# A change to a kernel

A Trainium2 kernel in Tile for eight cores. Each change is traced through the code before it is run; then its result is given, and at the end why.

## The inputs

From the reference program:

~~~python
D_MODEL = 1024
BATCH = 1
SEQ = 256
DEPTH = 2
GRID_W = 64
CTX_LEN = 256
N_EVEN = (DEPTH + 1) // 2
N_ODD = DEPTH // 2
MLA_HEADS = 8
MLA_NOPE = 64
MLA_ROPE = 32
MLA_V = 64
Q_LORA = 256
KV_LORA = 128
Q_BLOCK = 128
POOL_WINDOWS = (2, 4, 8, 16)
POOL_GROUP = 128
POOL_WIDTH = POOL_GROUP * len(POOL_WINDOWS)
RET_HEADS = 8
RET_DK = 128
RET_DV = 256
RET_CHUNK = 128
RET_QK_W = RET_HEADS * RET_DK
RET_V_W = RET_HEADS * RET_DV
D_FF = 4 * D_MODEL
ROPE_BASE = 10000.0
EPS = 1e-6
EVEN_IN = Q_LORA + KV_LORA + MLA_ROPE + POOL_WIDTH
EVEN_MIX = MLA_HEADS * MLA_V + POOL_WIDTH
ODD_IN = 2 * RET_QK_W + 2 * RET_V_W
ODD_MIX = RET_V_W
kernel_name = 'hybrid_mla_pool_retention_dit'
_drawn_inputs = setup_float32
def setup_float32(seed: int = 0) -> dict:
    key = jax.random.key(0)
    keys = jax.random.split(key, 22)
    def nrm(i, shape, scale=1.0):
        return jax.random.normal(keys[i], shape, jnp.float32) * scale
    def gain(i, shape):
        return 1.0 + nrm(i, shape, 0.02)
    D = D_MODEL
    return {
        'x': nrm(0, (BATCH, SEQ, D)),
        'c': nrm(1, (BATCH, D)),
        'ctx': nrm(2, (BATCH, CTX_LEN, D)),
        'c_ctx': nrm(3, (D,)),
        'w_ada': nrm(4, (DEPTH, D, 6 * D), 0.5 * D ** -0.5),
        'b_ada': nrm(5, (DEPTH, 6 * D), 0.02),
        'g_mix_pre': gain(6, (DEPTH, D)),
        'g_mix_post': gain(7, (DEPTH, D)),
        'g_ffn_pre': gain(8, (DEPTH, D)),
        'g_ffn_post': gain(9, (DEPTH, D)),
        'w_ffn_in': nrm(10, (DEPTH, D, D_FF), D ** -0.5),
        'w_ffn_out': nrm(11, (DEPTH, D_FF, D), D_FF ** -0.5),
        'w_in_even': nrm(12, (N_EVEN, D, EVEN_IN), D ** -0.5),
        'g_q_lora': gain(13, (N_EVEN, Q_LORA)),
        'g_kv_lora': gain(14, (N_EVEN, KV_LORA)),
        'w_uq': nrm(15, (N_EVEN, Q_LORA, MLA_HEADS * (MLA_NOPE + MLA_ROPE)), Q_LORA ** -0.5),
        'w_ukv': nrm(16, (N_EVEN, KV_LORA, MLA_HEADS * (MLA_NOPE + MLA_V)), KV_LORA ** -0.5),
        'w_pool': nrm(17, (N_EVEN, len(POOL_WINDOWS), POOL_GROUP, POOL_GROUP), POOL_GROUP ** -0.5),
        'pool_scale': gain(18, (N_EVEN, POOL_WIDTH)),
        'w_out_even': nrm(19, (N_EVEN, EVEN_MIX, D), EVEN_MIX ** -0.5),
        'w_in_odd': nrm(20, (N_ODD, D, ODD_IN), D ** -0.5),
        'w_out_odd': nrm(21, (N_ODD, ODD_MIX, D), ODD_MIX ** -0.5),
    }
def setup_float32(seed=0):
    import zlib
    import numpy as np
    out = dict(_drawn_inputs(seed))
    spreads = {}
    factors = {'g_mix_pre': 4.609,
     'g_mix_post': 6.765,
     'g_ffn_pre': 6.223,
     'g_ffn_post': 6.592,
     'g_q_lora': 8.0,
     'g_kv_lora': 8.0,
     'pool_scale': 8.0}
    for name, (base, spread) in spreads.items():
        noise = np.random.default_rng([zlib.crc32(name.encode()), seed]).standard_normal(out[name].shape)
        drawn = base * np.exp(spread * noise) if base else spread * noise
        out[name] = jnp.asarray(drawn.astype(out[name].dtype))
    for name, factor in factors.items():
        out[name] = (out[name] * factor).astype(out[name].dtype)
    return out
def setup_inputs():
    return {k: jnp.asarray(v).astype(jnp.bfloat16) for k, v in setup_float32(0).items()}
~~~

## The kernel

This version passes the check below.

~~~python
from contextlib import ExitStack
import ml_dtypes
import numpy as np
import concourse.bass as bass
from concourse import mybir
FP = mybir.dt.float32
BF = mybir.dt.bfloat16
ACT = mybir.ActivationFunctionType
ALU = mybir.AluOpType
AX = mybir.AxisListType
MESH = ("core_a", "core_b", "hbm")
GROUPS = [list(range(8))]
NP_BF = ml_dtypes.bfloat16
T = 32
TH = T // 2
EPS = 1e-6
def input_shard_spec():
    return {
        "x": (None, MESH, None),
        "ctx": (None, MESH, None),
        "c": (None, MESH),
        "c_ctx": (MESH,),
        "w_ada": (None, MESH, None),
        "w_ffn_in": (None, None, MESH),
        "w_ffn_out": (None, MESH, None),
        "w_out_odd": (None, MESH, None),
        "pool_scale": (None, MESH),
    }
def _angles(dim, n):
    half = dim // 2
    quarter = half // 2
    freqs = np.float32(10000.0) ** (-np.arange(0, half, 2, dtype=np.float32) / np.float32(half))
    tok = np.arange(n)
    pos = [(tok // 64).astype(np.float32), (tok % 64).astype(np.float32)]
    ang = np.concatenate([np.tile(p[:, None] * freqs[None, :], (1, 2)) for p in pos], axis=1)
    sign = np.tile(np.concatenate([-np.ones(quarter), np.ones(quarter)]), 2)
    return ang.astype(np.float64), sign
def _partner(dim):
    quarter = dim // 4
    return np.arange(dim) ^ quarter
def _tables():
    t = {}
    scale = (64 + 32) ** -0.5
    ang, sign = _angles(32, 256)
    cos, sin = np.cos(ang).T, (np.sin(ang) * sign).T
    tq = np.zeros((128, 512))
    tq[:64] = scale
    tq[64:96, :256] = cos * scale
    tq[96:, :256] = sin * scale
    tq[64:96, 256:] = scale
    swap = _partner(32)
    tkr = np.zeros((8, 128, 128))
    for r in range(8):
        own = slice(r * T, (r + 1) * T)
        tkr[r, :32, :T] = cos[:, own]
        tkr[r, :32, T:64] = 1.0
        tkr[r, :32, 64:64 + T] = sin[swap][:, own]
    dup = np.zeros((128, 128))
    for j in range(32):
        for dst in (64, 96):
            dup[j, dst + j] = 1.0
            dup[32 + j, dst + swap[j]] = 1.0
    t["ident"] = np.eye(128)
    band = np.zeros((8, 128, 2, 256))
    for r in range(8):
        w = (2, 4, 8, 16)[r // 2]
        m = np.zeros((256, 256))
        for o in range(256):
            lo, hi = max(o - w // 2, 0), min(o + w - w // 2, 256)
            m[lo:hi, o] += 1.0 / (hi - lo)
            m[o, o] -= 1.0
        band[r] = m.reshape(2, 128, 256).transpose(1, 0, 2)
    every = lambda a: np.broadcast_to(a, (8,) + a.shape)
    t["even"] = np.concatenate([tkr, every(dup), every(tq), band.reshape(8, 128, 512)], axis=2)
    ang, sign = _angles(128, 256)
    swap = _partner(128)
    rope = np.concatenate([np.cos(ang).T, (np.sin(ang) * sign).T[swap]], axis=1)
    perm = np.zeros((128, 128))
    perm[np.arange(128), swap] = 1.0
    logs = np.log1p(-np.exp2(-5.0 - np.arange(8, dtype=np.float64)))
    dec = np.zeros((8, 128, 4, 256))
    n = np.arange(256)
    for h in range(8):
        gf, gb = logs[h], logs[7 - h]
        l = np.arange(256)
        ctx = np.exp((n[None, :] + 1 + 255 - l[:, None]) * gf) + np.exp((256 - n[None, :] + l[:, None]) * gb)
        d = n[None, :] - l[:, None]
        lat = np.where(d >= 0, np.exp(np.maximum(d, 0) * gf), np.exp(np.maximum(-d, 0) * gb))
        full = np.concatenate([ctx, lat], axis=0) * 128 ** -0.5
        halves = full.reshape(4, 128, 8, 2, T // 2).transpose(1, 0, 3, 2, 4)
        dec[h] = halves.reshape(128, 4, 256)
    t["odd"] = np.concatenate([every(rope), every(perm), dec.reshape(8, 128, 1024)], axis=2)
    return {k: np.ascontiguousarray(v).astype(NP_BF) for k, v in t.items()}
def kernel(tc, ins, outs):
    nc = tc.nc
    V, S, P, SP, G = nc.vector, nc.scalar, nc.tensor, nc.sync, nc.gpsimd
    tab = {k: nc.inline_tensor(v, name=f"tab_{k}") for k, v in _tables().items()}
    pid = SP.partition_id()
    ET = mybir.EngineType
    SYNC = mybir.DependencyInfo(mybir.DependencyClass.Sync, mybir.DependencyReason.DATA)
    with ExitStack() as es:
        sb = es.enter_context(tc.sbuf_pool(name="sb", bufs=1))
        wk = es.enter_context(tc.sbuf_pool(name="wk", bufs=2))
        ps = es.enter_context(tc.psum_pool(name="ps", bufs=1))
        def tile(shape, dt, name):
            return sb.tile(shape, dt, name=name)
        def big(shape, dt=FP):
            return ps.tile(shape, dt, name="big", tag="big", bufs=6)
        def stat(shape, dt=FP):
            return ps.tile(shape, dt, name="stat", tag="stat", bufs=1)
        gate_on = [None]
        def load(t, src, eng=SP):
            i = eng.dma_start(out=t, in_=src)
            if gate_on[0] is not None:
                tc.add_manual_dep(i.ins, gate_on[0].ins.name, SYNC, reason="load window")
            return i
        HPART = {n: ((0, 2), (2, 8)) for n in ("h0lat", "h0ctx", "h1lat", "h1ctx")}
        HPART["h1ctx"] = ((0, 2), (2, 5), (5, 8))
        HPART.update({n: ((0, 4), (4, 8)) for n in ("h2a", "h2b")})
        WIDTH = {n: TH for n in ("y1a", "y1b", "h2a", "h2b", "f1a", "f1b")}
        width = lambda n: WIDTH.get(n, T)
        YPART = {n: ((0, 4), (4, 6), (6, 8)) for n in ("f0lat", "f1a", "f1b")}
        YPART.update({n: ((0, 4), (4, 8)) for n in ("y1a", "y1b")})
        YPART["f0ctx"] = ((0, 4), (4, 6), (6, 7), (7, 8))
        bufs = {}
        def dest(name, shape, dt=BF):
            bufs[name] = tile(shape, dt, "r_" + name)
        dest("modA", [128, 8, 32], FP)
        dest("modB", [128, 8, 16], FP)
        dest("modF", [128, 8, 32], FP)
        dest("modC", [128, 8, 48], FP)
        dest("modD", [128, 8, 32], FP)
        dest("modE", [128, 8, 32], FP)
        dest("lora0", [128, 8, 128])
        dest("lora1", [128, 8, 64])
        dest("lora2", [128, 8, 64])
        dest("pool", [128, 8, 64])
        dest("y0lat", [128, 8, T])
        dest("y0ctx", [128, 8, T])
        for n, parts in list(HPART.items()) + list(YPART.items()):
            for i, (k0, k1) in enumerate(parts):
                dest(n + str(i), [128, 8, (k1 - k0) * width(n)])
        dest("fin", [128, 8, 512])
        for g in range(2):
            for j in range(4):
                o = 64 * g + 32 * (j // 2)
                bufs[f"fin{g}{j}"] = bufs["fin"][o:o + TH, :, 256 * (j % 2):256 * (j % 2) + 256]
        fin = bufs.pop("fin")
        names = list(bufs)
        cc = es.enter_context(
            tc.collective(replica_groups=GROUPS, shared_outs=[bufs[n][:] for n in names], sems=len(names))
        )
        sems = dict(zip(names, cc.sems))
        es.enter_context(tc.manual_schedule(engines={ET.PE, ET.Activation, ET.DVE, ET.SP, ET.Pool}))
        def gather(name, src):
            inc = cc.remote_dma_broadcast_einops(bufs[name][:], src, remote_sem=sems[name], repeat="R p f -> S p R f")
            cc.wait_inc(sems[name], inc, acquire=[bufs[name][:]])
        def alltoall(name, src):
            inc = cc.remote_dma_broadcast_einops(bufs[name][:], src, remote_sem=sems[name], rearrange="R p S f -> S p R f")
            cc.wait_inc(sems[name], inc, acquire=[bufs[name][:]])
        cpair = tile([128, 2], BF, "cpair")
        vec2 = tile([67, 128], BF, "vec2")
        vec1 = tile([96, 128], BF, "vec1")
        xin = tile([64, 1024], BF, "xin")
        ident = tile([128, 128], BF, "ident")
        load(cpair[:, 0:1], ins["c"][0].unsqueeze(1), S)
        load(cpair[:, 1:2], ins["c_ctx"][:].unsqueeze(1), S)
        S.preload_act_table_set("natural_log_exp_and_others")
        wada = [sb.tile([128, 6144], BF, name="wada0", tag="wada0"), None]
        load(wada[0][:, 0:2048], ins["w_ada"][0, :, 0:2048])
        load(xin[0:T, :], ins["x"][0])
        load(ident[:], tab["ident"][:, :])
        load(xin[T:64, :], ins["ctx"][0])
        win = sb.tile([128, 8, 928], BF, name="win", tag="win")
        wsrc = ins["w_in_even"][0].rearrange("(k p) n -> p k n", p=128)
        load(win[:, 0:4, 0:512], wsrc[:, 0:4, 0:512])
        load(win[:, 4:6, 0:512], wsrc[:, 4:6, 0:512])
        for i, g in enumerate(("g_mix_pre", "g_mix_post", "g_ffn_pre", "g_ffn_post")):
            load(vec2[16 * i:16 * i + 16, :], ins[g][:, :].rearrange("l (k p) -> (l k) p", p=128), G)
        load(vec2[64:66, :], ins["g_q_lora"][0].rearrange("(k p) -> k p", p=128), G)
        load(vec2[66:67, :], ins["g_kv_lora"][0:1, :], G)
        load(vec1[:], ins["b_ada"][:, :].rearrange("l (c p) -> (l c) p", p=128), S)
        eps = tile([128, 1], FP, "eps")
        V.memset(eps[:], EPS)
        ones = {}
        for n in (1024, 256, 128):
            ones[n] = tile([128, 128], BF, f"ones{n}")
            V.memset(ones[n][:], 1.0 / n)
        blank = tile([128, 512], BF, "blank")
        V.memset(blank[:], 0.0)
        lk = tile([128, T, 2, 2], BF, "lk")
        V.memset(lk[:], 0.0)
        lq = [tile([128, T, 2], BF, f"lq{s}") for s in range(2)]
        vv = tile([128, 4, 128], BF, "vv")
        V.memset(vv[:, :, 64:128], 0.0)
        pw = tile([128, 2, 2, 128], BF, "pw")
        V.memset(pw[:, :, :, 0:64], 0.0)
        wk2 = tile([128, 128], BF, "wk2")
        V.memset(wk2[:, 64:128], 0.0)
        psc_b = tile([128, 1], BF, "psc_b")
        V.memset(psc_b[0:64, :], 1.0)
        pwarm = ps.tile([128, 512], FP, name="pwarm", tag="pwarm", bufs=1)
        def warm(n, w=512):
            for _ in range(n):
                P.matmul(pwarm[:, 0:w], lhsT=blank[:, 0:128], rhs=blank[:, 0:w], start=True, stop=True)
        def rstd(dst, src_ps):
            lg = wk.tile([128, dst.free_size()], FP, name="lg", tag="lg%d" % dst.free_size())
            S.activation(lg[:], src_ps, ACT.Ln, bias=eps[:], scale=1.0)
            S.activation(dst, lg[:], ACT.Exp, scale=-0.5)
        warm(7)
        cond = tile([128, 2], BF, "cond")
        ce = tile([128, 2], FP, "ce")
        S.activation(ce[:], cpair[:], ACT.Exp, scale=-1.0)
        V.tensor_scalar_add(ce[:], ce[:], 1.0)
        V.reciprocal(ce[:], ce[:])
        V.tensor_mul(cond[:], ce[:], cpair[:])
        modT = [tile([128, 48, 2], FP, f"modT{l}") for l in range(2)]
        bT = tile([128, 96], FP, "bT")
        def ada_part(name, parts, eng=None, send=True):
            n = sum(c1 - c0 for _, c0, c1 in parts)
            pm = big([128, n, 2])
            o = 0
            for l, c0, c1 in parts:
                for c in range(c0, c1):
                    P.matmul(pm[:, o, :], lhsT=wada[l][:, c * 128:(c + 1) * 128], rhs=cond[:], start=True, stop=True)
                    o += 1
            src = tile([128, n * 2], FP, "s_" + name)
            i = (eng.copy if eng else V.tensor_copy)(src[:], pm[:].rearrange("p c s -> p (c s)"))
            if send:
                gather(name, src[:])
                return i
            return lambda: gather(name, src[:])
        def ada_sum(name, parts):
            o = 0
            for l, c0, c1 in parts:
                m = modT[l][:, c0:c1, :]
                n = c1 - c0
                V.tensor_reduce(out=m.rearrange("p c s -> p (c s)"), in_=bufs[name][:, :, 2 * o:2 * (o + n)].rearrange("p r f -> p f r"), axis=AX.X, op=ALU.add)
                V.tensor_add(m, m, bT[:, 48 * l + c0:48 * l + c1].unsqueeze(2).to_broadcast([128, n, 2]))
                o += n
        def gain1(l, v, gi, name):
            a = name if not isinstance(name, str) else tile([128, 8, 2], FP, name)
            V.scalar_tensor_tensor(out=a[:], in0=modT[l][:, 8 * v:8 * v + 8, :], scalar=1.0,
                                   in1=gT(gi, l).unsqueeze(2).to_broadcast([128, 8, 2]), op0=ALU.add, op1=ALU.mult)
            return a
        def gate(l, v, gi, name):
            a = tile([128, 8, 2], FP, name)
            V.tensor_mul(a[:], modT[l][:, 8 * v:8 * v + 8, :], gT(gi, l).unsqueeze(2).to_broadcast([128, 8, 2]))
            return a
        PF = [(0, 24, 40)]
        PA, PB, PC, PD, PE = [(0, 0, 16)], [(0, 16, 24)], [(0, 40, 48), (1, 0, 16)], [(1, 16, 32)], [(1, 32, 48)]
        gate_on[0] = ada_part("modA", PA)
        load(win[:, 6:8, 0:512], wsrc[:, 6:8, 0:512])
        even = tile([128, 1280], BF, "even")
        tabe = lambda a, b: tab["even"][bass.ds(pid, 1), :, a:b].rearrange("a p f -> (a p) f")
        load(even[:, 0:128], tabe(0, 128))
        load(win[:, :, 512:928], wsrc[:, :, 512:928])
        load(even[:, 128:768], tabe(128, 768))
        tkr, dup, tq = even[:, 0:128], even[:, 128:256], even[:, 256:768]
        band = even[:, 768:1280].rearrange("p (c f) -> p c f", c=2)
        wq = tile([128, 2, 96], BF, "wq")
        load(wq[:], ins["w_uq"][0, :, bass.ds(pid * 96, 96)].rearrange("(k p) n -> p k n", p=128))
        wkv = tile([128, 128], BF, "wkv")
        load(wkv[:], ins["w_ukv"][0, :, bass.ds(pid * 128, 128)])
        load(even[:, 768:1280], tabe(768, 1280))
        wpool = tile([128, 64], BF, "wpool")
        load(wpool[:], ins["w_pool"][0, bass.ds(pid // 2, 1), :, bass.ds((pid % 2) * 64, 64)].rearrange("a p f -> (a p) f"))
        load(wada[0][:, 2048:3072], ins["w_ada"][0, :, 2048:3072])
        px = big([128, 8, 64], BF)
        for k in range(8):
            P.transpose(px[:, k, :], xin[:, k * 128:(k + 1) * 128], ident[0:64, 0:64])
        res = [tile([128, 8, T], FP, f"res{s}") for s in range(2)]
        sqx = tile([128, 8, 64], BF, "sqx")
        S.activation(sqx[:], px[:], ACT.Square)
        pss = stat([128, 64])
        for k in range(8):
            P.matmul(pss[:], lhsT=ones[1024][:], rhs=sqx[:, k, :], start=k == 0, stop=k == 7)
        pv = stat([128, 164], BF)
        P.transpose(pv[:, 0:67], vec2[:], ident[0:67, 0:67])
        P.transpose(pv[:, 68:164], vec1[:], ident[0:96, 0:96])
        warm(8)
        rx = tile([128, 64], FP, "rx")
        rstd(rx[:], pss[:])
        vT = tile([128, 67], FP, "vT")
        gT = lambda i, l: vT[:, 16 * i + 8 * l:16 * i + 8 * l + 8]
        xh = sb.tile([128, 8, 64], FP, name="xh", tag="xh")
        V.tensor_mul(xh[:], px[:], rx[:].unsqueeze(1).to_broadcast([128, 8, 64]))
        V.tensor_copy(bT[:], pv[:, 68:164])
        V.tensor_copy(vT[:], pv[:, 0:67])
        for s in range(2):
            S.copy(res[s][:], px[:, :, s * T:(s + 1) * T])
        ada_sum("modA", PA)
        Bb = tile([128, 8, 2], BF, "Bb")
        S.copy(Bb[:], modT[0][:, 0:8, :])
        A = gain1(0, 1, 0, "A01")
        hb = tile([128, 8, 2, T], BF, "hb")
        ht = xh[:].rearrange("p k (s t) -> p k s t", s=2)
        for q in range(2):
            r = slice(4 * q, 4 * q + 4)
            V.tensor_mul(hb[:, r], ht[:, r], A[:, r].unsqueeze(3).to_broadcast([128, 4, 2, T]))
        pu = [big([128, n, 64]) for n in (1, 1, 1, 1, 4)]
        cols = [0, 128, 256, 384, 416, 544, 672, 800]
        def latent(m, shift):
            i, o = (m, 0) if m < 4 else (4, m - 4)
            for k in range(8):
                rhs = Bb[:, k, :].unsqueeze(2).to_broadcast([128, 2, T]) if shift else hb[:, k, :, :]
                P.matmul(pu[i][:, o, :].rearrange("p (s t) -> p s t", s=2), lhsT=win[:, k, cols[m]:cols[m] + 128],
                         rhs=rhs, start=shift and k == 0, stop=not shift and k == 7)
        for m in range(3):
            latent(m, True)
        for m in range(3):
            latent(m, False)
        squ = tile([128, 3, 64], BF, "squ")
        for m in range(3):
            S.activation(squ[:, m, :], pu[m][:, 0, :], ACT.Square)
        psu = stat([128, 2, 64])
        latent(3, True)
        latent(3, False)
        for k in range(2):
            P.matmul(psu[:, 0, :], lhsT=ones[256][:], rhs=squ[:, k, :], start=k == 0, stop=k == 1)
        P.matmul(psu[:, 1, :], lhsT=ones[128][:], rhs=squ[:, 2, :], start=True, stop=True)
        ru = tile([128, 2, 64], FP, "ru")
        rstd(ru[:].rearrange("p a b -> p (a b)"), psu[:].rearrange("p a b -> p (a b)"))
        st = lambda a: a.rearrange("p (s t) -> p s t", s=2)
        ls = lambda c: lk[:, :, :, c].rearrange("p t s -> p s t")
        for q in range(2):
            V.tensor_mul(ls(1)[32 * q:32 * q + 32], st(pu[3][0:32, 0, :]), st(tkr[0:32, 64 * q:64 * q + 64]))
        wq2 = tile([128, 2, 128], BF, "wq2")
        V.tensor_mul(ls(0), st(pu[2][:, 0, :]), st(ru[:, 1, :]))
        gather("lora0", lk[:].rearrange("p t s c -> p (t s c)"))
        for s in range(2):
            for c in range(2):
                gate_on[0] = V.tensor_mul(lq[s][:, :, c], pu[c][:, 0, s * T:s * T + T], ru[:, 0, s * T:s * T + T])
            gather(f"lora{1 + s}", lq[s][:].rearrange("p t c -> p (t c)"))
        for m in range(4, 8):
            latent(m, True)
            latent(m, False)
        load(psc_b[64:128, :], ins["pool_scale"][0].unsqueeze(1))
        wlast = sb.tile([128, 8192], BF, name="wfull", tag="wlast")
        wfull = wlast[:].rearrange("p (r n) -> p r n", r=8)
        def load_full(n, h):
            load(wfull[64 * h:64 * h + 64, :, 512 * n:512 * n + 512],
                 ins["w_out_even"][0, 512 * h:512 * h + 512, 512 * n:512 * n + 512].rearrange("(r p) n -> p r n", p=64))
        load_full(0, 0)
        V.tensor_scalar_mul(wk2[:, 0:64], wkv[:, 0:64], vT[:, 66:67])
        for k in range(2):
            V.tensor_scalar_mul(wq2[:, k, 0:96], wq[:, k, :], vT[:, 64 + k:65 + k])
        for h in range(2):
            for a in range(2):
                o = 96 + 16 * h + 8 * a
                i = 64 + 16 * h + 8 * (1 - a)
                V.tensor_copy(wq2[:, :, o:o + 8], wq2[:, :, i:i + 8])
        psrc = tile([128, 8, T, 2], BF, "psrc")
        for j in range(2):
            gate_on[0] = S.copy(psrc[:].rearrange("p (g j) t s -> p g j s t", j=2)[:, :, j],
                                pu[4][:].rearrange("p g (s t) -> p g s t", s=2))
        alltoall("pool", psrc[:].rearrange("p a t s -> p a (t s)"))
        wv2 = tile([128, 64], BF, "wv2")
        V.tensor_scalar_mul(wv2[:], wkv[:, 64:128], vT[:, 66:67])
        load_full(0, 1)
        load_full(1, 0)
        load_full(1, 1)
        wfi = [tile([128, 8, 512], BF, "wfi0"), None]
        wfo = [tile([128, 4, 1024], BF, "wfo0"), None]
        def load_in(l, h):
            load(wfi[l][:, :, 256 * h:256 * h + 256], ins["w_ffn_in"][l].rearrange("(k p) n -> p k n", p=128)[:, :, 256 * h:256 * h + 256])
        def load_out(l, h):
            load(wfo[l][:, 2 * h:2 * h + 2, :], ins["w_ffn_out"][l].rearrange("(k p) n -> p k n", p=128)[:, 2 * h:2 * h + 2, :])
        lkv = bufs["lora0"][:].rearrange("p r (t s c) -> p (r t) s c", c=2, s=2)
        lqs = [bufs[f"lora{1 + s}"][:].rearrange("p r (t c) -> p (r t) c", c=2) for s in range(2)]
        tokens = lambda c, s: lkv[:, :, s, c] if c < 2 else lqs[s][:, :, c - 2]
        qT = [tile([128, 256], BF, f"qT{s}") for s in range(2)]
        kT = tile([128, 512], BF, "kT")
        def queries(s):
            pq = big([128, 256])
            for k in range(2):
                P.matmul(pq[:], lhsT=wq2[:, k, :], rhs=tokens(2 + k, s), start=k == 0, stop=k == 1)
            V.tensor_mul(qT[s][:], pq[:], tq[:, s * 256:(s + 1) * 256])
        def keys(i, s):
            pk = big([128, 256])
            P.matmul(pk[:], lhsT=wk2[:], rhs=tokens(0, s), start=True, stop=False)
            P.matmul(pk[:], lhsT=dup, rhs=tokens(1, s), start=False, stop=True)
            S.copy(kT[:, i * 256:(i + 1) * 256], pk[:])
        keys(0, 1)
        keys(1, 0)
        queries(0)
        queries(1)
        scL = [big([128, 512]) for j in range(2)]
        for j in range(2):
            P.matmul(scL[j][:], lhsT=qT[0][:, j * 128:(j + 1) * 128], rhs=kT[:], start=True, stop=True)
        pvv = big([128, 4, 64])
        for c in range(4):
            s, half = (1, c) if c < 2 else (0, c - 2)
            P.matmul(pvv[:, c, :], lhsT=lkv[:, 128 * half:128 * half + 128, s, 0], rhs=wv2[:], start=True, stop=True)
        S.copy(vv[:, :, 0:64], pvv[:])
        pool = bufs["pool"][:].rearrange("p r (t s) -> p (r t) s", s=2)
        ppw = big([128, 2, 2, 64])
        for s in range(2):
            for half in range(2):
                P.matmul(ppw[:, s, half, :], lhsT=pool[:, 128 * half:128 * half + 128, s], rhs=wpool[:], start=True, stop=True)
        scC = big([128, 2, 256])
        for j in range(2):
            P.matmul(scC[:, j, :], lhsT=qT[1][:, j * 128:(j + 1) * 128], rhs=kT[:, 0:256], start=True, stop=True)
        el = [tile([128, 512], BF, f"e0{j}") for j in range(2)]
        dl = [tile([128, 1], FP, f"den0{j}") for j in range(2)]
        nl = [tile([128, 1], FP, f"nm0{j}") for j in range(2)]
        nc_ = tile([128, 2], FP, "nm1")
        ec = tile([128, 2, 256], BF, "e1")
        dc = tile([128, 2], FP, "den1")
        psc = tile([128, 1], FP, "psc")
        mixT = [tile([128, 256], BF, f"mixT{s}") for s in range(2)]
        ptL = tile([128, 4, 256], BF, "ptL")
        ptC = tile([128, 2, 256], BF, "ptC")
        def peak(j):
            V.tensor_reduce(out=nl[j][:], in_=scL[j][:], axis=AX.X, op=ALU.max, negate=True)
        def expo(j):
            S.activation(el[j][:], scL[j][:], ACT.Exp, bias=nl[j][:], accum_out=dl[j][:])
        def weigh(j):
            V.reciprocal(dl[j][:], dl[j][:])
            V.tensor_scalar_mul(el[j][:], el[j][:], dl[j][:])
        def turn(j):
            pt = big([128, 4, 128], BF)
            for c in range(4):
                P.transpose(pt[:, c, :], el[j][:, c * 128:(c + 1) * 128], ident[:])
            return pt
        peak(0)
        expo(0)
        peak(1)
        expo(1)
        S.copy(pw[:, :, :, 64:128], ppw[:])
        V.tensor_copy(psc[:], psc_b[:])
        weigh(0)
        weigh(1)
        warm(2)
        for j in range(2):
            pt = turn(j)
            V.tensor_copy(ptL[:, :, j * 128:(j + 1) * 128], pt[:])
        gate_on[0] = ada_part("modB", PB)
        V.tensor_reduce(out=nc_[:], in_=scC[:], axis=AX.X, op=ALU.max, negate=True)
        def pooled(s):
            pmix = big([128, 256])
            for c in range(2):
                P.matmul(pmix[:], lhsT=pw[:, s, c, :], rhs=band[:, c, :], start=c == 0, stop=False)
            return pmix
        def mix(s, pmix, pt, nk):
            for c in range(nk):
                P.matmul(pmix[:], lhsT=vv[:, c, :], rhs=pt[:, c, :], start=False, stop=c == nk - 1)
            i = S.activation(mixT[s][:], pmix[:], ACT.Copy, scale=psc[:])
            alltoall(("y0lat", "y0ctx")[s], mixT[s][:].rearrange("p (a t) -> p a t", a=8))
            return i
        gate_on[0] = mix(0, pooled(0), ptL, 4)
        pmix_c = pooled(1)
        warm(4)
        load(wada[0][:, 3072:5120], ins["w_ada"][0, :, 3072:5120])
        load_in(0, 0)
        for j in range(2):
            S.activation(ec[:, j, :], scC[:, j, :], ACT.Exp, bias=nc_[:, j:j + 1], accum_out=dc[:, j:j + 1])
        V.reciprocal(dc[:], dc[:])
        for j in range(2):
            V.tensor_scalar_mul(ec[:, j, :], ec[:, j, :], dc[:, j:j + 1])
        def merge(name, half):
            py = big([128, 4, width(name)])
            for i, (k0, k1) in enumerate(YPART[name]):
                if k0 // 4 == half:
                    for r in range(8):
                        P.matmul(py[:, k0 - 4 * half:k1 - 4 * half, :].rearrange("p k t -> p (k t)"), lhsT=ident[:], rhs=bufs[name + str(i)][:, r, :], start=r == 0, stop=r == 7)
            return py
        def merge_v(name):
            m = sb.tile([128, 512], FP, name="m_" + name, tag="xh")
            V.tensor_reduce(out=m[:, 0:128], in_=bufs[name + "0"][:].rearrange("p r f -> p f r"), axis=AX.X, op=ALU.add)
            merged[name] = m[:, 0:128].rearrange("p (k t) -> p k t", t=T)
        merged = {}
        def owned(name, half):
            py = big([128, 4, T])
            for m in range(4):
                for r in range(8):
                    P.matmul(py[:, m, :], lhsT=wfull[:, r, (4 * half + m) * 128:(4 * half + m + 1) * 128], rhs=bufs[name][:, r, :], start=r == 0, stop=r == 7)
            return py
        def mean_square(sq, name, n):
            p = stat([128, n])
            for k in range(8):
                P.matmul(p[:], lhsT=ones[1024][:], rhs=sq[:, k, :], start=k == 0, stop=k == 7)
            r = tile([128, n], FP, name)
            rstd(r[:], p[:])
            return r[:].unsqueeze(1).to_broadcast([128, 8, n])
        def chain(s, name, halves, gt, hname, a=None, b=None, token_major=False, late=None, tok=slice(0, T), split=False):
            n = tok.stop - tok.start
            rs = res[s][:, :, tok]
            col = lambda t, s: t[:, :, s:s + 1].to_broadcast([128, 8, n])
            z = wk.tile([128, 8, n], FP, name="z", tag=f"z{n}")
            sq = wk.tile([128, 8, n], BF, name="sq", tag=f"sq{n}")
            for i, half in enumerate(halves):
                py = half()
                py = py[:] if i or name not in merged else py
                o = slice(4 * i, 4 * i + 4)
                S.activation(sq[:, o], py, ACT.Square)
                V.tensor_mul(z[:, o], py, col(gt, s)[:, o])
                yield None
            r = mean_square(sq, "r" + name, n)
            yield None
            V.tensor_mul(z[:], z[:], r)
            V.tensor_add(rs, rs, z[:])
            if n < T or split:
                yield None
            u = wk.tile([128, 8, n], FP, name="u", tag=f"u{n}")
            sq = wk.tile([128, 8, n], BF, name="sq", tag=f"sq{n}")
            V.tensor_mul(sq[:], rs, rs)
            if split:
                yield None
            if late:
                late()
            V.tensor_mul(u[:], rs, col(a, s))
            yield None
            r = mean_square(sq, "r" + hname, n)
            yield None
            parts = HPART[hname]
            if b is not None:
                for k0, k1 in parts:
                    V.tensor_mul(u[:, k0:k1], u[:, k0:k1], r[:, k0:k1])
            for m, (k0, k1) in enumerate(parts):
                o = slice(k0, k1)
                h = tile([128, (k1 - k0) * n], BF, f"s_{hname}{m}")
                hv = h[:].rearrange("p (t k) -> p k t", k=k1 - k0) if token_major else h[:].rearrange("p (k t) -> p k t", k=k1 - k0)
                i = V.tensor_mul(hv, u[:, o], r[:, o]) if b is None else V.tensor_add(hv, u[:, o], col(b, s)[:, o])
                gather(hname + str(m), h[:])
            yield i
        def part(parts, k):
            return next((i, k - k0, k1 - k0) for i, (k0, k1) in enumerate(parts) if k0 <= k < k1)
        def hview(name):
            def at(k):
                i, o, n = part(HPART[name], k)
                return bufs[name + str(i)][:].rearrange("p r (k t) -> p r k t", k=n)[:, :, o, :]
            return at
        def shift(l, bb, o, pool=stat, cs=range(4)):
            pb = pool([128, len(cs), 2])
            for i, c in enumerate(cs):
                for k in range(8):
                    P.matmul(pb[:, i, :], lhsT=wfi[l][:, k, c * 128:(c + 1) * 128], rhs=bb[:, k, :], start=k == 0, stop=k == 7)
            S.copy(o[:, cs[0]:cs[-1] + 1, :], pb[:])
        def outlet(name):
            w = width(name)
            src = [sb.tile([128, 8, k1 - k0, w], BF, name=f"s_{name}{i}", tag=f"s_part{(k1 - k0) * w}", bufs={128: 2, 64: 6, 32: 4}[(k1 - k0) * w])
                   for i, (k0, k1) in enumerate(YPART[name])]
            def at(c, n=1):
                i, o, _ = part(YPART[name], c)
                return src[i][:, :, o, :] if n == 1 else src[i][:, :, o:o + n, :]
            def done(c):
                i, o, n = part(YPART[name], c)
                if o == n - 1:
                    alltoall(name + str(i), src[i][:].rearrange("p s j t -> p s (j t)"))
            at.done = done
            return at
        def project(name, w, rhs, nk, ahead=0):
            out = outlet(name)
            def mm(py, c, k0, k1):
                for k in range(k0, k1):
                    P.matmul(py, lhsT=w(k)[:, c * 128:(c + 1) * 128], rhs=rhs(k), start=k == 0, stop=k == nk - 1)
            n = 8 * width(name)
            m = 256 // n
            one = (ahead + m - 1) // m * m
            groups = [(c, 1) for c in range(one)] + [(c, m) for c in range(one, 8, m)]
            if m > 1:
                groups[-1:] = [(6, 1), (7, 1)]
            pys = [big([128, 1, n]) for _ in range(ahead)]
            for k0, k1 in ((0, nk - 2), (nk - 2, nk - 1)):
                for c in range(ahead):
                    mm(pys[c][:, 0, :], c, k0, k1)
            yield None
            for b, (c0, m) in enumerate(groups):
                py = pys[b] if b < ahead else big([128, m, n])
                for c in range(m):
                    mm(py[:, c, :], c0 + c, nk - 1 if b < ahead else 0, nk)
                o = out(c0, m).rearrange("p s j t -> p j s t") if m > 1 else out(c0)
                i = py[:].rearrange("p j (s t) -> p j s t", s=8) if m > 1 else py[:, 0, :].rearrange("p (s t) -> p s t", s=8)
                last = S.copy(o, i) if b % 2 and c0 != 6 or m > 1 or c0 == 7 else V.tensor_copy(o, i)
                out.done(c0 + m - 1)
                yield last
        def ffn(l, s, hname, fname, bias):
            h = hview(hname)
            n = 8 * width(hname)
            hid = sb.tile([128, 4, 256], BF, name="hid" + hname, tag="hid", bufs=2)
            phs = []
            k1 = HPART[hname][0][1]
            k2 = (k1 + 8) // 2
            def mm(c, k0, k1):
                for k in range(k0, k1):
                    P.matmul(phs[c][:], lhsT=wfi[l][:, k, c * 128:(c + 1) * 128], rhs=h(k), start=k == 0, stop=k == 7)
            for c in range(4):
                phs.append(big([128, n]))
                mm(c, 0, k1)
                yield None
            for c in range(4):
                ph = phs[c]
                mm(c, k1, k2)
                yield None
                mm(c, k2, 8)
                yield None
                rl = wk.tile([128, 256], BF, name="rl", tag="rl", bufs=4)
                S.activation(rl[:, 0:n], ph[:], ACT.Relu, bias=bias[:, c, s:s + 1])
                V.tensor_mul(hid[:, c, 0:n], rl[:, 0:n], rl[:, 0:n])
                yield None
            yield from project(fname, lambda k: wfo[l][:, k, :], lambda k: hid[:, k, 0:n], 4, ahead=3)
        def run(g, n=99):
            last = None
            for _ in range(n):
                try:
                    last = next(g)
                except StopIteration:
                    break
            return last
        ada_sum("modB", PB)
        G01 = gate(0, 2, 1, "G01")
        A02 = tile([128, 8, 2], FP, "A02")
        B02 = tile([128, 8, 2], BF, "B02")
        def mod_f():
            ada_sum("modF", PF)
            gain1(0, 4, 2, A02)
        gl = chain(0, "y0lat", [lambda h=h: owned("y0lat", h) for h in range(2)], G01, "h0lat", A02, late=mod_f)
        run(gl, 2)
        ptc = big([128, 2, 2, 128], BF)
        for j in range(2):
            for c in range(2):
                P.transpose(ptc[:, c, j, :], ec[:, j, c * 128:(c + 1) * 128], ident[:])
        V.tensor_copy(ptC[:], ptc[:].rearrange("p c j t -> p c (j t)"))
        run(gl, 1)
        ada_part("modF", PF, S)
        gate_on[0] = mix(1, pmix_c, ptC, 2)
        load_in(0, 1)
        warm(5)
        run(gl, 2)
        gate_on[0] = run(gl, 1)
        V.tensor_copy(B02[:], modT[0][:, 24:32, :])
        load_out(0, 0)
        load(wada[0][:, 5120:6144], ins["w_ada"][0, :, 5120:6144])
        load_out(0, 1)
        wada[1] = sb.tile([128, 6144], BF, name="wada1", tag="win")
        load(wada[1][:, 0:2048], ins["w_ada"][1, :, 0:2048])
        gc = chain(1, "y0ctx", [lambda h=h: owned("y0ctx", h) for h in range(2)], G01, "h0ctx", A02)
        run(gc, 2)
        b02 = tile([128, 4, 2], FP, "b02")
        shift(0, B02, b02, cs=range(2))
        warm(1)
        f = ffn(0, 0, "h0lat", "f0lat", b02)
        run(f, 1)
        run(gc, 1)
        run(f, 3)
        shift(0, B02, b02, cs=range(2, 4))
        run(gc, 1)
        run(f, 3)
        run(f, 2)
        run(gc, 1)
        run(f, 3)
        gate_on[0] = run(gc)
        wodd = ins["w_in_odd"][0].rearrange("(k p) n -> p k n", p=128)
        wqk = tile([128, 2, 8, 128], BF, "wqk")
        load(wqk[:, 1], wodd[:, :, bass.ds(pid * 128 + 1024, 128)])
        gate_on[0] = run(f)
        load(wqk[:, 0], wodd[:, :, bass.ds(pid * 128, 128)])
        wlate = sb.tile([128, 6144], BF, name="wlate", tag="wada0")
        wv = tile([128, 8, 257], BF, "wv")
        wg = wlate[:, 0:2048].rearrange("p (k n) -> p k n", k=8)
        woo = wlate[:, 2048:4096].rearrange("p (k n) -> p k n", k=2)
        ada_part("modC", PC)
        load(wv[:, :, 0:256], wodd[:, :, bass.ds(pid * 256 + 2048, 256)])
        load(wg, wodd[:, :, bass.ds(pid * 256 + 4096, 256)])
        odd = tile([128, 1664], BF, "odd")
        load(odd[:], tab["odd"][bass.ds(pid, 1), :, :].rearrange("a p f -> (a p) f"))
        rope, perm = odd[:, 0:512].rearrange("p (c f) -> p c f", c=2), odd[:, 512:640]
        dec = odd[:, 640:1664].rearrange("p (c f) -> p c f", c=4)
        f = ffn(0, 1, "h0ctx", "f0ctx", b02)
        run(f, 4)
        merge_v("f0lat")
        ada_sum("modC", PC)
        G02 = gate(0, 5, 3, "G02")
        A11 = gain1(1, 1, 0, "A11")
        B11 = modT[1][:, 0:8, :]
        gl = chain(0, "f0lat", [lambda: merged["f0lat"], lambda: merge("f0lat", 1)], G02, "h1lat", A11, B11, token_major=True, split=True)
        run(gl, 2)
        run(f, 1)
        run(gl, 1)
        run(f, 2)
        run(gl, 1)
        wvm = tile([128, 8], FP, "wvm")
        def wv_mean(k0, k1):
            for k in range(k0, k1):
                junk = wk.tile([128, 256], BF, name="junk", tag="junk")
                S.activation(junk[:], wv[:, k, 0:256], ACT.Copy, scale=-1.0 / 256, accum_out=wvm[:, k:k + 1])
        run(f, 3)
        run(gl, 1)
        run(f, 3)
        run(gl, 1)
        run(f, 3)
        run(gl, 2)
        run(f, 1)
        gate_on[0] = run(f)
        load(wada[1][:, 2048:4096], ins["w_ada"][1, :, 2048:4096])
        load(wada[1][:, 4096:6144], ins["w_ada"][1, :, 4096:6144])
        load(woo, ins["w_out_odd"][0].rearrange("(k p) n -> p k n", p=128))
        wlast2 = sb.tile([128, 8192], BF, name="wlast2", tag="wlast")
        wfi[1] = wlast2[:, 0:4096].rearrange("p (k n) -> p k n", k=8)
        wfo[1] = wlast2[:, 4096:8192].rearrange("p (k n) -> p k n", k=4)
        def tview(name):
            def at(k):
                i, o, n = part(HPART[name], k)
                return bufs[name + str(i)][:].rearrange("p r (t k) -> p (r t) k", k=n)[:, :, o]
            return at
        hl, hc = tview("h1lat"), tview("h1ctx")
        vr = tile([128, 4, 256], BF, "vr")
        krT = tile([128, 512], BF, "krT")
        qrT = tile([128, 256], BF, "qrT")
        def value_mm(pv2, h, j, k0, k1):
            for k in range(k0, k1):
                P.matmul(pv2[:], lhsT=h(k)[:, 128 * j:128 * j + 128], rhs=wv[:, k, :], start=k == 0, stop=k == 7)
        def centered(c, pv2, o=0):
            vm = wk.tile([128, 1], FP, name="vm", tag="vm")
            S.copy(vm[:], pv2[:, 256 - o:257 - o])
            S.activation(vr[:, c, o:256], pv2[:, 0:256 - o], ACT.Identity, bias=vm[:])
            return vm
        def values(h, j, c):
            pv2 = big([128, 257])
            value_mm(pv2, h, j, 0, 8)
            centered(c, pv2)
        def raw_mm(pr, i, h, k0=0, k1=8):
            for k in range(k0, k1):
                P.matmul(pr[:], lhsT=wqk[:, i, k, :], rhs=h(k), start=k == 0, stop=k == 7)
        def spread(pr):
            t = wk.tile([128, 2, 256], BF, name="rt", tag="rt")
            for c in (1, 0):
                V.tensor_mul(t[:, c, :], pr[:], rope[:, c, :])
            return t
        def turned(t):
            pr = big([128, 256])
            P.matmul(pr[:], lhsT=perm, rhs=t[:, 1, :], start=True, stop=True)
            return pr
        pg = big([128, 2, 256])
        def gates(j, k0=0, k1=8):
            for k in range(k0, k1):
                P.matmul(pg[:, j, :], lhsT=wg[:, k, j * 128:(j + 1) * 128], rhs=hl(k), start=k == 0, stop=k == 7)
        prk = big([128, 256])
        raw_mm(prk, 1, hl)
        merge_v("f0ctx")
        tk = spread(prk)
        wv_mean(0, 3)
        gc = chain(1, "f0ctx", [lambda: merged["f0ctx"], lambda: merge("f0ctx", 1)], G02, "h1ctx", A11, B11, token_major=True)
        run(gc, 2)
        prq = big([128, 256])
        raw_mm(prq, 0, hl, 0, 4)
        run(gc, 1)
        raw_mm(prq, 0, hl, 4, 8)
        pk_ = turned(tk)
        wv_mean(3, 6)
        gates(0)
        gates(1, 0, 4)
        run(gc, 1)
        V.tensor_add(krT[:, 256:512], pk_[:], tk[:, 0, :])
        wv_mean(6, 8)
        V.tensor_copy(wv[:, :, 256:257], wvm[:].unsqueeze(2))
        run(gc, 1)
        gates(1, 4, 8)
        gate_on[0] = run(gc)
        tq_ = spread(prq)
        load_in(1, 0)
        load_in(1, 1)
        load_out(1, 0)
        load_out(1, 1)
        gs = tile([128, 2, 256], BF, "gs")
        ge = sb.tile([128, 2, 256], FP, name="ge", tag="ge")
        S.activation(ge[:], pg[:], ACT.Exp, scale=-1.0)
        pr = tile([128, 4, 256], BF, "pr")
        values(hl, 0, 2)
        def scores(m):
            sc = big([128, 2, 256])
            for j in range(2):
                c = 2 * m + j
                P.matmul(sc[:, j, :], lhsT=krT[:, c * 128:(c + 1) * 128], rhs=qrT[:], start=True, stop=True)
            for g in range(2):
                i = slice(128 * g, 128 * g + 128)
                V.tensor_mul(pr[:, 2 * m:2 * m + 2, i], sc[:, :, i], dec[:, 2 * m:2 * m + 2, i])
        natural = lambda t: t.rearrange("p (r g t) -> p r g t", r=8, g=2)
        halved = lambda t: t.rearrange("p (g r t) -> p r g t", r=8, g=2)
        pvl = big([128, 257])
        value_mm(pvl, hl, 1, 0, 6)
        pq_ = turned(tq_)
        value_mm(pvl, hl, 1, 6, 8)
        centered(3, pvl)
        V.tensor_add(halved(qrT[:]), natural(pq_[:]), natural(tq_[:, 0, :]))
        V.tensor_scalar_min(ge[:], ge[:], 1e18)
        pkc = big([128, 256])
        raw_mm(pkc, 1, hc, 0, 2)
        scores(1)
        raw_mm(pkc, 1, hc, 2, 8)
        S.copy(krT[:, 0:256], pkc[:])
        S.activation(ge[:], ge[:], ACT.Ln, bias=1.0)
        S.activation(ge[:], ge[:], ACT.Exp, scale=-1.0)
        po = [big([128, 2, 128]) for g in range(2)]
        def attend(g, d, c, start=False, stop=False):
            P.matmul(po[g][:, d, :], lhsT=vr[:, c, d * 128:(d + 1) * 128], rhs=pr[:, c, 128 * g:128 * g + 128], start=start, stop=stop)
        for g in range(2):
            for d in range(2):
                attend(g, d, 2, start=d == 0)
                attend(g, d, 3)
        scores(0)
        for d in range(2):
            V.tensor_mul(halved(gs[:, d, :]), natural(pg[:, d, :]), natural(ge[:, d, :]))
        values(hc, 0, 0)
        vm = None
        for cols in (slice(128, 257), slice(0, 128)):
            pv3 = big([128, cols.stop - cols.start])
            for k in range(8):
                P.matmul(pv3[:], lhsT=hc(k)[:, 128:256], rhs=wv[:, k, cols], start=k == 0, stop=k == 7)
            if vm is None:
                vm = centered(1, pv3, 128)
            else:
                S.activation(vr[:, 1, 0:128], pv3[:], ACT.Identity, bias=vm[:])
        for g in range(2):
            for d in range(2):
                attend(g, d, 0)
        sqo, og, yo = [[tile([128, 2, 128], BF, f"{n}{g}") for g in range(2)] for n in ("sqo", "og", "yo")]
        ro = [tile([128, 128], BF, f"ro{g}") for g in range(2)]
        for g in range(2):
            for d in (1, 0):
                attend(g, d, 1, stop=d == 0)
            S.activation(sqo[g][:], po[g][:], ACT.Square)
            V.tensor_mul(og[g][:], po[g][:], gs[:, :, 128 * g:128 * g + 128])
        ada_part("modD", PD, S)
        def variance(g):
            pvar = stat([128, 128])
            for d in range(2):
                P.matmul(pvar[:], lhsT=ones[256][:], rhs=sqo[g][:, d, :], start=d == 0, stop=d == 1)
            rstd(ro[g][:], pvar[:])
        def outward(src, c):
            py = big([128, 2, 128])
            for j in range(2):
                for k in range(2):
                    P.matmul(py[:, j, :], lhsT=woo[:, k, (c + j) * 128:(c + j + 1) * 128], rhs=src[:, k, :], start=k == 0, stop=k == 1)
            return py[:].rearrange("p j (s t) -> p j s t", s=8)
        outs1 = [outlet("y1a"), outlet("y1b")]
        dst = lambda g, c: outs1[g](c, 2).rearrange("p s j t -> p j s t")
        def first_features(g):
            V.tensor_mul(yo[g][:], og[g][:], ro[g][:].unsqueeze(1).to_broadcast([128, 2, 128]))
            for c in (0, 2):
                V.tensor_mul(dst(g, c), pys[g][c // 2], ro[g][:].rearrange("p (s t) -> p s t", s=8).unsqueeze(1).to_broadcast([128, 2, 8, TH]))
                outs1[g].done(c + 1)
        def last_features(g):
            for c in (4, 6):
                S.copy(dst(g, c), outward(yo[g], c))
                outs1[g].done(c + 1)
        pys = [[], []]
        variance(0)
        for c in (0, 2):
            pys[0].append(outward(og[0], c))
        variance(1)
        pys[1].append(outward(og[1], 0))
        first_features(0)
        last_features(0)
        pys[1].append(outward(og[1], 2))
        first_features(1)
        ada_part("modE", PE, S)
        last_features(1)
        ada_sum("modD", PD)
        G11 = gate(1, 2, 1, "G11")
        A12 = tile([128, 8, 2], FP, "A12")
        B12 = tile([128, 8, 2], BF, "B12")
        V.tensor_copy(B12[:], modT[1][:, 24:32, :])
        b12 = tile([128, 4, 2], FP, "b12")
        def half_chain(name, g, gt, hname, a=None):
            return chain(0, name, [lambda h=h: merge(name, h) for h in range(2)], gt, hname, a, tok=slice(TH * g, TH * g + TH))
        ga = half_chain("y1a", 0, G11, "h2a", A12)
        gb = half_chain("y1b", 1, G11, "h2b", A12)
        run(ga, 2)
        warm(1)
        run(ga, 1)
        ada_sum("modE", PE)
        gain1(1, 4, 2, A12)
        run(ga, 2)
        run(gb, 3)
        warm(2)
        run(ga, 1)
        warm(2)
        shift(1, B12, b12, big)
        run(gb, 1)
        run(ga, 1)
        rbf = tile([128, 8, T], BF, "rbf")
        S.copy(rbf[:], res[0][:])
        run(gb, 2)
        prt = big([128, 2, 128], BF)
        for c in range(8):
            P.transpose(prt[32 * (c // 2):32 * (c // 2) + 32, c % 2, :], rbf[:, c, :], ident[:], tile_position=(0, 32 * (c // 2)))
        run(gb, 1)
        G12 = gate(1, 5, 3, "G12")
        resT = tile([128, 256], BF, "resT")
        S.copy(resT[:], prt[:].rearrange("p a b -> p (a b)"))
        fa = ffn(1, 0, "h2a", "f1a", b12)
        fb = ffn(1, 0, "h2b", "f1b", b12)
        run(fa, 16)
        run(fb, 2)
        run(fa)
        ov = outs[0][0].rearrange("(r t) (j f) -> j t r f", t=T, j=2)
        def turn(pf, src, cs):
            for c in cs:
                j = c // 2
                P.transpose(pf[32 * j:32 * j + 32, c % 2, :], src(c), ident[:], tile_position=(0, 32 * j))
        def finale(g, name):
            z, sq = [wk.tile([128, 8, 2, TH], BF, name=n, tag=n) for n in ("zf", "sqf")]
            both = lambda t, k: t[:, k].rearrange("p m t -> p (m t)")
            pf = big([128, 2, 128], BF)
            r = tile([128, 1], FP, "r" + name)
            def merge_square(i):
                k0, k1 = YPART[name][i]
                n = k1 - k0
                py = big([128, n, TH])
                for q in range(8):
                    P.matmul(py[:].rearrange("p k t -> p (k t)"), lhsT=ident[:], rhs=bufs[name + str(i)][:, q, :], start=q == 0, stop=q == 7)
                twice = py[:].unsqueeze(2).to_broadcast([128, n, 2, TH])
                S.activation(sq[:, k0:k1], twice, ACT.Square)
                V.tensor_mul(z[:, k0:k1], twice, G12[:, k0:k1, 0:1].unsqueeze(3).to_broadcast([128, n, 2, TH]))
            def mean(p, k0, k1):
                for j in range(4):
                    for k in range(k0, k1):
                        P.matmul(p[32 * j:32 * j + 32, :], lhsT=both(sq, k), rhs=ones[1024][:, 0:1], start=k == 0, stop=k == 7, tile_position=(0, 32 * j))
            turned_z = lambda k0, k1: turn(pf, lambda c: both(z, c), range(k0, k1))
            merge_square(0)
            yield None
            merge_square(1)
            yield None
            merge_square(2)
            if g == 0:
                turned_z(0, 6)
            yield None
            p = stat([128, 1])
            mean(p, 0, 6)
            if g == 1:
                turned_z(0, 4)
            mean(p, 6, 8)
            rstd(r[:], p[:])
            yield None
            turned_z(4 if g else 6, 8)
            fs = tile([128, 256], BF, f"fs{g}")
            V.scalar_tensor_tensor(out=fs[:], in0=pf[:].rearrange("p a b -> p (a b)"), scalar=r[:], in1=resT[:], op0=ALU.mult, op1=ALU.add)
            for j in range(4):
                o = 32 * j + TH * g
                gather(f"fin{g}{j}", fs[o:o + TH, :])
            for j in range(2):
                o = 64 * g + 32 * j
                SP.dma_start(out=ov[j, TH * g:TH * g + TH], in_=fin[o:o + TH])
            yield None
        ga = finale(0, "f1a")
        gb = finale(1, "f1b")
        run(fb, 14)
        run(ga, 2)
        run(fb)
        run(ga, 1)
        run(gb, 1)
        run(ga, 1)
        run(gb, 2)
        run(ga)
        run(gb)
~~~

## The check

Each version is built for the chip and then run in the instruction-level simulator with its race detector on. The run must end, and the outputs must be finite and agree with the reference within bounds. A version can fail by a data race, a semaphore race, a deadlock, NaN or inf, wrong values, a read of memory that it has not written, or a refusal by the build. The simulator fills memory that was never written with NaN and refuses most reads of bytes that still belong to an earlier tile. Tile gives a tile its slot at its first write; tiles of one tag take their slots in the order in which the code first writes them, while other ready work may be reordered; a deadlock over slots is found when the kernel is built.

## Change 1, to the kernel above

~~~diff
--- before.py
+++ after.py
@@ -182,6 +182,8 @@
         load(vec1[:], ins["b_ada"][:, :].rearrange("l (c p) -> (l c) p", p=128), S)
         eps = tile([128, 1], FP, "eps")
         V.memset(eps[:], EPS)
+        mhalf = tile([128, 32], FP, "mhalf")
+        V.memset(mhalf[:], -0.5)
         ones = {}
         for n in (1024, 256, 128):
             ones[n] = tile([128, 128], BF, f"ones{n}")
@@ -204,6 +206,10 @@
             for _ in range(n):
                 P.matmul(pwarm[:, 0:w], lhsT=blank[:, 0:128], rhs=blank[:, 0:w], start=True, stop=True)
         def rstd(dst, src_ps):
+            if dst.free_size() <= 32:
+                nc.gpsimd.tensor_scalar(out=dst, in0=src_ps, scalar1=EPS, scalar2=None, op0=ALU.add)
+                nc.gpsimd.tensor_tensor(out=dst, in0=dst, in1=mhalf[:, 0:dst.free_size()], op=ALU.pow)
+                return
             lg = wk.tile([128, dst.free_size()], FP, name="lg", tag="lg%d" % dst.free_size())
             S.activation(lg[:], src_ps, ACT.Ln, bias=eps[:], scale=1.0)
             S.activation(dst, lg[:], ACT.Exp, scale=-0.5)
~~~

### Trace

1. The diff, hunk by hunk.
   - Hunk 1 adds `mhalf = tile([128, 32], FP, "mhalf")` in pool `sb` (bufs=1), its own tag, 128 bytes per partition, and `V.memset(mhalf[:], -0.5)` on the Vector queue after the `eps` memset.
   - Hunk 2 changes `rstd(dst, src_ps)`. When `dst.free_size() <= 32`, two GpSimd instructions replace the Ln and Exp activations: a `tensor_scalar` add of `EPS` with `in0=src_ps`, then a `tensor_tensor` pow with `mhalf`, in place on `dst`. Otherwise the old path stays. The tags `lg32`, `lg16` and `lg1` are no longer used.

2. `mhalf`: written once over [128, 32], all columns. The first read is inside `rstd`, with `mhalf[:, 0:dst.free_size()]`, at most 32 columns. The name is bound before `def rstd`, and before the first call. The bytes are therefore written under that name, and the extent fits. Growth is 128 bytes per partition, less the dropped `lg32`, `lg16` and `lg1` buffers, two each: 2 * (128 + 64 + 4) = 392 bytes before padding. Space does not grow in any way that matters.

3. Which calls take the new branch?
   - `rstd(rx[:], pss[:])`: `rx` is [128, 64], free size 64, old path.
   - `rstd(ru[:].rearrange("p a b -> p (a b)"), ...)`: 128, old path.
   - `mean_square` in `chain`: `r = tile([128, n], FP, name)`, then `rstd(r[:], p[:])`. For `y0lat`, `tok=slice(0, T)` gives n = 32, and 32 <= 32 takes the new branch. The half chains have n = 16, also new.
   - `variance(g)`: `ro[g]` is [128, 128], old path.
   - `finale`: `r = tile([128, 1])`, free size 1, new path.

   The branch is live, and its first use is the second mean-square stage or earlier of `gl` on `y0lat`: `run(gl, 2)` does the two halves, then `run(gl, 1)` calls `mean_square(sq, "ry0lat", 32)`.

4. What memory is the operand in? In `mean_square`, `p = stat([128, n])`. The helper is `return ps.tile(shape, dt, name="stat", tag="stat", bufs=1)`, and `ps = es.enter_context(tc.psum_pool(name="ps", bufs=1))`. So `src_ps` is a PSUM address, filled by `P.matmul(p[:], lhsT=ones[1024][:], ...)`. The new line `nc.gpsimd.tensor_scalar(out=dst, in0=src_ps, ...)` names the GpSimd engine explicitly, so no engine choice can move it elsewhere. Is a GpSimd read of PSUM legal? The Trainium skill's PSUM page says GpSimd has no PSUM read or write port, and that any GpSimd instruction with a PSUM operand fails the back end's verifier. No copy to SBUF stands between `p` and the instruction. The suspicion holds: the operand is illegal for its engine.

5. Does any call in the new branch avoid PSUM? In `finale`, `p = stat([128, 1])` is PSUM as well, and `half_chain` goes through the same `mean_square`. Every instance of the first GpSimd instruction reads PSUM, on every schedule.

6. The second instruction, for completeness: `tensor_tensor(out=dst, in0=dst, in1=mhalf[...], op=ALU.pow)`. All three operands are fp32 in SBUF, with equal shapes [128, n]. Both instructions work per partition, so each Q7 core reads back only its own partitions. The skill's warning about a Pool instruction reading partitions another core wrote does not bite here. Whether `pow` is accepted on GpSimd, the Trainium skill does not say. Mathematically, (x + 1e-6) to the power -0.5 equals the old exp(-0.5 * ln(x + eps)), so values would differ only by rounding and the small errors of Ln, Exp and `pow`.

7. Neighbours and removed instructions. On the Pool queue the earlier instructions are the `G` loads of `vec2`; gathers and all-to-alls are issued through `cc`, whose engine is not printed. `manual_schedule` includes `ET.Pool`, so the new instructions keep program order there. Each waits for the `mean_square` matmuls, and the following `V.tensor_mul(z[:], z[:], r)` waits for them. The chain of waits runs forward: matmul, Pool, Vector. No cycle appears from the printed lines. The removed activations leave `S.preload_act_table_set("natural_log_exp_and_others")` still valid for the other calls. The single `stat` slot is released after the Pool read instead of the Scalar read, again a forward dependency. No race or deadlock is found.

8. Weighing. One certain fault stands: `in0=src_ps` on GpSimd is a PSUM operand, at build time, in every n = 32, 16 and 1 call. It is met before any simulation of values, and numerics or ordering never come into play. The unresolved point about `pow` on GpSimd would end in the same kind of refusal. The forecast is that the build rejects the kernel because GpSimd cannot access PSUM.

Verdict before the run: the build refuses it (chance of passing: 3 in 100).

### Result

The version was refused by the build.

~~~text
ValueError: I-692 (InstTensorScalarPtr): ins[0], tensor 'stat_682', is in PSUM, which the Pool engine (nc.gpsimd) cannot read or write, and the compiler refuses it. Issue this instruction on nc.vector or nc.scalar, or give it a tensor in SBUF
~~~

## Trying a fix

Step 4 already found this: `ins[0]`, `stat_682`, is a `stat` tile passed as `src_ps`, and the refused `InstTensorScalarPtr` I-692 is the GpSimd `tensor_scalar`. VectorE can make that PSUM read and leave the sum in SBUF, where GpSimd's `pow` can stay.

~~~diff
--- before.py
+++ after.py
@@ -208,5 +208,5 @@
         def rstd(dst, src_ps):
             if dst.free_size() <= 32:
-                nc.gpsimd.tensor_scalar(out=dst, in0=src_ps, scalar1=EPS, scalar2=None, op0=ALU.add)
+                V.tensor_scalar_add(dst, src_ps, EPS)
                 nc.gpsimd.tensor_tensor(out=dst, in0=dst, in1=mhalf[:, 0:dst.free_size()], op=ALU.pow)
                 return
~~~

VectorE may read PSUM, and `V.tensor_scalar_add` with an immediate is already used on `ce`. All small `rstd` calls pass through this line, so no Pool instruction keeps a PSUM operand. No tile is added; the waits run from matmul to Vector to Pool to Vector, all forward. The remaining risk is that the build or simulator refuses `ALU.pow` in a GpSimd `tensor_tensor`, which the first refusal would have hidden. A pass is more likely than not. Chance of passing: 77 in 100.

The patched version passed the check.

The run confirms that with the `EPS` add on VectorE the build accepts the kernel, and that the check accepts `ALU.pow` in the GpSimd `tensor_tensor`, its order and its values; the patched version was not run on a chip. The patch cures the fault. It gives up only the add's place on GpSimd: `pow`, `mhalf` and the bypass of Ln and Exp stay. No other place needs mending.

## Why change 1 failed

The deciding rule, that GpSimd can neither read nor write PSUM, is on the Trainium skill's PSUM page, and the build enforces it. Before the change, `rstd` read `src_ps` only through `S.activation(lg[:], src_ps, ACT.Ln, ...)` on ScalarE, which may read PSUM, and the tile `lg` between the two activations lay in SBUF.

On a chip. The build refuses this version, so no program exists and nothing reaches a chip.

The trace in hindsight. The forecast was right. Step 4 decided it, and step 5 rightly extended it to every call in the branch. Step 7 names only the waits around the first `mean_square` of a chain: after the second one the reader is a product of `u` and `r`, and in `finale` the matmuls are those of `mean` and the reader is `V.scalar_tensor_tensor`. Those waits run forward as well. Step 6 left open whether `pow` is accepted on GpSimd, and step 8 guessed that the point "would end in the same kind of refusal"; the patched version keeps that instruction and passes, so the guess is false for this check. That run also bears out step 6 on values, and step 7 on races and deadlocks as far as the two versions agree: in the patched version the PSUM read is on the Vector queue.

To carry over. When a change moves work inside a shared helper to GpSimd, follow each operand through the callers that reach the new branch to the pool that allocates it; one PSUM tile there is enough for a refusal.
